# Hybrid mLSTM and gated short-convolution block with adaptive RMS norm

A Trainium2 kernel in Tile, and a series of changes to it. Each change is traced through the code, then its result is given.

The kernel walks a fixed list `UNITS` of 128 x 1024 weight blocks, loading each by DMA into `raw` and splitting it into an F32R head and a remainder, so that each large product is formed from three F32R matmuls. A second stream of `w_ada` pieces is reduced on VectorE into shift, scale and gate, and each group of four shift and scale pieces yields one block of the normalized input in `hH` and `hL`. `stream` fixes how pieces and weights interleave, and `advance(n + HD)` runs two units ahead of the matmuls. Evacuations follow the matmuls, while the mLSTM, convolution and gate work sits in a first-in first-out queue of fillers, one of which runs after each outer and inner unit. Large SBUF tags such as `s0` to `s7` and `cb` are reused by successive tiles, and the tile framework derives the waits for the tiles' data from the accesses in traced order.

## The reference

~~~python
import jax, jax.numpy as jnp
from jax import lax
import numpy as np
D_MODEL = 2048
BATCH = 1
SEQ = 256
DEPTH = 1
MLSTM_HEADS = 8
MLSTM_QK_DIM = 128
MLSTM_V_DIM = 256
MLSTM_QK_WIDTH = MLSTM_HEADS * MLSTM_QK_DIM
MLSTM_V_WIDTH = MLSTM_HEADS * MLSTM_V_DIM
CHUNK = 64
CONV_WIDTH = D_MODEL
CONV_GROUPS = 16
CONV_K = 3
EPS = 1e-6
SPLIT_WIDTHS = (
    MLSTM_QK_WIDTH, MLSTM_QK_WIDTH,
    MLSTM_V_WIDTH, MLSTM_V_WIDTH, MLSTM_V_WIDTH,
    MLSTM_HEADS, MLSTM_HEADS,
    CONV_WIDTH, CONV_WIDTH, CONV_WIDTH, CONV_WIDTH,
    D_MODEL, D_MODEL,
)
IN_WIDTH = sum(SPLIT_WIDTHS)
kernel_name = "hybrid_mlstm_shortconv_gated_block"
def _split_offsets():
    offs, acc = [], 0
    for w in SPLIT_WIDTHS:
        offs.append(acc)
        acc += w
    return offs
def rms_norm(x, w):
    xf = x.astype(jnp.float32)
    y = xf * lax.rsqrt(jnp.mean(xf * xf, axis=-1, keepdims=True) + EPS)
    return (y * w.astype(jnp.float32)).astype(x.dtype)
def mlstm_chunkwise(q, k, v, i_pre, f_pre):
    f32 = jnp.float32
    bsz, s, h, dk = q.shape
    dv = v.shape[-1]
    nc = s // CHUNK
    def to_chunks(t):
        t = t.astype(f32).reshape((bsz, nc, CHUNK, h) + t.shape[3:])
        return jnp.moveaxis(t, (1, 3), (0, 2))
    qc = to_chunks(q) * (dk ** -0.5)
    kc = to_chunks(k)
    vc = to_chunks(v)
    log_i = to_chunks(i_pre)
    log_f = to_chunks(jax.nn.log_sigmoid(f_pre.astype(f32)))
    causal = jnp.tril(jnp.ones((CHUNK, CHUNK), dtype=bool))
    def step(carry, inp):
        c_state, n_state, m_state = carry
        qb, kb, vb, li, lf = inp
        b = jnp.cumsum(lf, axis=-1)
        g = b[..., -1]
        d_intra = b[..., :, None] - b[..., None, :] + li[..., None, :]
        d_intra = jnp.where(causal, d_intra, -jnp.inf)
        d_inter = b + m_state[..., None]
        m_row = jnp.maximum(d_inter, jnp.max(d_intra, axis=-1))
        w_intra = jnp.exp(d_intra - m_row[..., None])
        w_inter = jnp.exp(d_inter - m_row)
        scores = jnp.einsum('bhld,bhsd->bhls', qb, kb) * w_intra
        num = jnp.einsum('bhls,bhsv->bhlv', scores, vb) \
            + w_inter[..., None] * jnp.einsum('bhld,bhdv->bhlv', qb, c_state)
        den = jnp.sum(scores, axis=-1) + w_inter * jnp.einsum('bhld,bhd->bhl', qb, n_state)
        h_out = num / jnp.maximum(jnp.abs(den), jnp.exp(-m_row))[..., None]
        d_state = g[..., None] - b + li
        m_new = jnp.maximum(g + m_state, jnp.max(d_state, axis=-1))
        ws = jnp.exp(d_state - m_new[..., None])
        keep = jnp.exp(g + m_state - m_new)
        c_new = keep[..., None, None] * c_state + jnp.einsum('bhs,bhsd,bhsv->bhdv', ws, kb, vb)
        n_new = keep[..., None] * n_state + jnp.einsum('bhs,bhsd->bhd', ws, kb)
        return (c_new, n_new, m_new), h_out
    init = (jnp.zeros((bsz, h, dk, dv), f32), jnp.zeros((bsz, h, dk), f32), jnp.zeros((bsz, h), f32))
    _, hs = lax.scan(step, init, (qc, kc, vc, log_i, log_f))
    hs = jnp.moveaxis(hs, (0, 2), (1, 3))
    return hs.reshape(bsz, s, h, dv)
def causal_depthwise_conv(u, w):
    ch = u.shape[-1]
    return lax.conv_general_dilated(
        u, w[:, None, :].astype(u.dtype), window_strides=(1,), padding=[(CONV_K - 1, 0)],
        dimension_numbers=('NWC', 'WIO', 'NWC'), feature_group_count=ch)
def setup_inputs(seed: int = 0) -> dict:
    key = jax.random.key(seed)
    ks = jax.random.split(key, 16)
    d = D_MODEL
    nrm = jax.random.normal
    x = nrm(ks[0], (BATCH, SEQ, d), jnp.float32)
    c = nrm(ks[1], (BATCH, d), jnp.float32)
    norm1_w = 1.0 + 0.05 * nrm(ks[2], (DEPTH, d), jnp.float32)
    w_ada = 0.3 * d ** -0.5 * nrm(ks[3], (DEPTH, d, 3 * d), jnp.float32)
    b_ada = 0.02 * nrm(ks[4], (DEPTH, 3 * d), jnp.float32)
    w_in = d ** -0.5 * nrm(ks[5], (DEPTH, d, IN_WIDTH), jnp.float32)
    b_in = 0.02 * nrm(ks[6], (DEPTH, IN_WIDTH), jnp.float32)
    offs = _split_offsets()
    f_off = offs[6]
    b_in = b_in.at[:, f_off:f_off + MLSTM_HEADS].add(jnp.linspace(3.0, 6.0, MLSTM_HEADS, dtype=jnp.float32))
    conv_w = CONV_K ** -0.5 * nrm(ks[7], (DEPTH, CONV_K, CONV_WIDTH), jnp.float32)
    headnorm_w = 1.0 + 0.05 * nrm(ks[8], (DEPTH, MLSTM_V_WIDTH), jnp.float32)
    w_proj_a = MLSTM_V_WIDTH ** -0.5 * nrm(ks[9], (DEPTH, MLSTM_V_WIDTH, d), jnp.float32)
    w_proj_b = CONV_WIDTH ** -0.5 * nrm(ks[10], (DEPTH, CONV_WIDTH, d), jnp.float32)
    w_out = d ** -0.5 * nrm(ks[11], (DEPTH, d, d), jnp.float32)
    normf_w = 1.0 + 0.05 * nrm(ks[12], (d,), jnp.float32)
    return {"x": x, "c": c, "norm1_w": norm1_w, "w_ada": w_ada, "b_ada": b_ada,
            "w_in": w_in, "b_in": b_in, "conv_w": conv_w, "headnorm_w": headnorm_w,
            "w_proj_a": w_proj_a, "w_proj_b": w_proj_b, "w_out": w_out, "normf_w": normf_w}
def reference(x, c, norm1_w, w_ada, b_ada, w_in, b_in, conv_w, headnorm_w,
              w_proj_a, w_proj_b, w_out, normf_w):
    bsz, s, d = x.shape
    offs = _split_offsets()
    split_points = offs[1:]
    c_act = jax.nn.silu(c)
    for l in range(DEPTH):
        mod = c_act @ w_ada[l] + b_ada[l]
        shift, scale, gate = jnp.split(mod, 3, axis=-1)
        h = rms_norm(x, norm1_w[l]) * (1.0 + scale[:, None, :]) + shift[:, None, :]
        proj = h @ w_in[l] + b_in[l]
        (q, k, v, o, z_a, i_pre, f_pre, u, b_gate, c_gate, z_b, g_a, g_b) = \
            jnp.split(proj, split_points, axis=-1)
        h_a = mlstm_chunkwise(
            q.reshape(bsz, s, MLSTM_HEADS, MLSTM_QK_DIM),
            k.reshape(bsz, s, MLSTM_HEADS, MLSTM_QK_DIM),
            v.reshape(bsz, s, MLSTM_HEADS, MLSTM_V_DIM),
            i_pre, f_pre)
        h_a = jax.nn.sigmoid(o.astype(jnp.float32)).reshape(bsz, s, MLSTM_HEADS, MLSTM_V_DIM) * h_a
        h_a = rms_norm(h_a, headnorm_w[l].reshape(MLSTM_HEADS, MLSTM_V_DIM))
        h_a = h_a.reshape(bsz, s, MLSTM_V_WIDTH).astype(x.dtype) * jax.nn.silu(z_a)
        y_a = h_a @ w_proj_a[l]
        h_b = b_gate * causal_depthwise_conv(c_gate * u, conv_w[l])
        y_b = (h_b * jax.nn.silu(z_b)) @ w_proj_b[l]
        merged = jax.nn.sigmoid(g_a) * y_a + jax.nn.sigmoid(g_b) * y_b
        x = x + gate[:, None, :] * (merged @ w_out[l])
    return rms_norm(x, normf_w)
_drawn_inputs = setup_inputs
def setup_inputs(seed=0):
    import zlib
    import numpy as np
    out = dict(_drawn_inputs(seed))
    spreads = {}
    factors = {'norm1_w': 5.51, 'b_ada': 4.959, 'headnorm_w': 200.0}
    for name, (base, spread) in spreads.items():
        noise = np.random.default_rng([zlib.crc32(name.encode()), seed]).standard_normal(out[name].shape)
        drawn = base * np.exp(spread * noise) if base else spread * noise
        out[name] = __import__('jax').numpy.asarray(drawn.astype(out[name].dtype))
    for name, factor in factors.items():
        out[name] = (out[name] * factor).astype(out[name].dtype)
    return out
~~~

## The kernel

This version passes the check below.

~~~python
from collections import deque
from contextlib import ExitStack
import concourse.bass as bass
import concourse.tile as tile
from concourse import mybir
from concourse._compat import with_exitstack
F32 = mybir.dt.float32
F32R = mybir.dt.float32r
AF = mybir.ActivationFunctionType
ALU = mybir.AluOpType
PSUM = bass.MemoryType.PSUM
S, D, NH, DK, DV = 256, 2048, 8, 128, 256
EPS = 1e-6
OFF = {"qk": 0, "v": 2048, "o": 4096, "z": 6144, "if": 8192, "u": 8208, "B": 10256, "C": 12304,
       "zb": 14352, "gA": 16400, "gB": 18448}
COLS = ["n1", "b_shift", "b_scale", "b_gate", "qk", "gA", "gB", "u", "B", "C", "zb", "cw0", "cw1", "cw2"]
COL = {n: 16 * i for i, n in enumerate(COLS)}
NCOL = 16 * len(COLS) + 1
ROWS = ["c", "v", "o", "z", "hn", "nf"]
SEGMENTS = [("qk", 0, 2), ("v", 0, 3), ("o", 0, 3), ("z", 0, 7), ("gA", 0, 11),
            ("qk", 2, 16), ("v", 3, 16), ("o", 3, 16), ("z", 7, 16), ("gA", 11, 16)]
ADA = (1, 0.84, 0.35)
FEATURE = ("qk", "gA")
KEEP = 4
WARM = (14, 0, 4, 12)
def units():
    for grp, k0, k1 in SEGMENTS:
        for k in range(k0, k1):
            for half in range(2):
                yield ("outer", grp, k, half)
    for i in range(2):
        yield ("if", "if", i, 0)
    for j in range(4):
        for i in range(8):
            yield ("inner", "gB", j, i)
    for j in range(4):
        for grp in ("u", "C", "B", "zb"):
            for i in range(8):
                yield ("inner", grp, j, i)
    for j in range(4):
        for grp in ("yA", "yB"):
            for i in range(8):
                yield ("inner", grp, j, i)
    for k in range(16):
        for half in range(2):
            yield ("out", "out", k, half)
UNITS = list(units())
@with_exitstack
def body(ctx: ExitStack, tc: tile.TileContext, wu, wa, xT_d, x_d, cols_d, rows_d, out_d):
    nc = tc.nc
    act, dve, pool, pe, sync = nc.scalar, nc.vector, nc.gpsimd, nc.tensor, nc.sync
    slots = ctx.enter_context(tc.tile_pool(name="slots", bufs=1))
    wp = ctx.enter_context(tc.tile_pool(name="wp", bufs=1))
    ps = ctx.enter_context(tc.tile_pool(name="ps", bufs=2, space=PSUM))
    ctx.enter_context(tc.manual_schedule())
    RAW, AB, HL, HD = 6, 4, 3, 2
    def slot(tag, shape, name, dt=F32):
        return slots.tile(shape, dt, name=name, tag=tag)
    def psum(tag, name):
        return ps.tile([128, 2, 512], F32, name=name, tag=tag)
    def bcast_row(name, lo=0, n=D):
        return bass.AP(tensor=rows_d.tensor, offset=rows_d.offset + ROWS.index(name) * D + lo, ap=[[0, 128], [1, n]])
    cols = slot("cols", [128, NCOL], "cols")
    ident = slot("ident", [128, 128], "ident")
    ones = slot("ones", [128, 128], "ones")
    eps_c = slot("eps", [128, 1], "eps_c")
    dummy = slot("dummy", [128, 1], "dummy")
    def col(name, i, n=1):
        return cols[:, COL[name] + i:COL[name] + i + n]
    c_b = slot("cb", [128, D], "c_b")
    xT = slot("s2", [128, 16, S], "xT")
    c_row = slot("s3", [128, D], "c_row")
    pool.memset(c_row, 0.0)
    act.dma_start(c_row[0:1, :], rows_d[ROWS.index("c"):ROWS.index("c") + 1, :])
    for i in range(4):
        sync.dma_start(xT[:, 4 * i:4 * i + 4, :], xT_d[:, 4 * i:4 * i + 4, :])
    sync.dma_start(cols, cols_d)
    dve.memset(ones, 1.0)
    dve.memset(eps_c, EPS)
    dve.memset(dummy, 1.0)
    pool.affine_select(ident, ones, pattern=[[-1, 128]], compare_op=ALU.is_equal, fill=0.0, base=0,
                       channel_multiplier=1)
    NU = len(UNITS)
    pieces = [(part, k, half) for k in range(16) for part in (1, 0) for half in range(2)]
    pieces += [(2, k, half) for k in range(16) for half in range(2)]
    stream = []
    at = [0.0] * 4
    for n in range(4, len(pieces)):
        at.append(ADA[0] if n == 4 else at[-1] + 1.0 / ADA[1 if pieces[n][0] < 2 else 2])
    nxt = 0
    for u in range(NU):
        need = 4 * (UNITS[u][2] + 1) if UNITS[u][0] == "outer" else 64
        while nxt < len(pieces) and (at[nxt] <= u or nxt < need):
            stream.append(("a", nxt))
            nxt += 1
        stream.append(("w", u))
    raw, head, rest, ada = {}, {}, {}, {}
    state = {"issued": 0, "done": 0, "w": 0, "a": 0}
    def issue():
        while state["issued"] < len(stream):
            what, n = stream[state["issued"]]
            if what == "w":
                if n >= state["w"] + RAW:
                    return
                raw[n] = wp.tile([128, 1024], F32, name=f"raw{n}", tag="raw", bufs=RAW)
                sync.dma_start(raw[n], wu[n])
            else:
                if n >= state["a"] + AB:
                    return
                ada[n] = wp.tile([128, 1024], F32, name=f"ada{n}", tag="ada", bufs=AB)
                part, k, half = pieces[n]
                sync.dma_start(ada[n], wa[part, k, half])
            state["issued"] += 1
    issue()
    act.activation(dummy, dummy, AF.Silu)
    warm = psum("a", "warm")
    def keep_warm(n):
        for _ in range(n):
            pe.matmul(warm[:, 0, 0:128], lhsT=ones, rhs=ones, start=True, stop=True)
    keep_warm(WARM[0])
    cps = []
    for i in range(2):
        cp = psum("g", f"c{i}")
        cps.append(cp)
        for b in range(2):
            lo = 1024 * i + 512 * b
            pe.matmul(cp[:, b, :], lhsT=ones, rhs=c_row[:, lo:lo + 512], start=True, stop=True)
    keep_warm(WARM[1])
    ssq = psum("a", "ssq")
    sqs = []
    def silu_c(j):
        act.activation(c_b[:, 1024 * j:1024 * j + 1024], cps[j].rearrange("p a n -> p (a n)"), AF.Silu)
    for i in range(4):
        sq = slot(f"s{4 + i}", [128, 4, S], f"sq{i}")
        sqs.append(sq)
        act.activation(sq, xT[:, 4 * i:4 * i + 4, :], AF.Square)
        if i == 2:
            silu_c(0)
        if i % 2 == 1:
            pool.tensor_tensor(sq, sq, sqs[i - 1], op=ALU.add)
            for b in range(4):
                pe.matmul(ssq[:, 0, 0:S], lhsT=ones, rhs=sq[:, b, :], start=(i == 1 and b == 0), stop=(i == 3 and b == 3))
            keep_warm(WARM[2] if i == 1 else 0)
    silu_c(1)
    act.activation(dummy, ones[:, 0:1], AF.Sqrt)
    std_b = slot("std", [128, S], "std_b")
    rstd_b = slot("rstd", [128, S], "rstd_b")
    act.activation(std_b, ssq[:, 0, 0:S], AF.Sqrt, bias=eps_c, scale=1.0 / D)
    act.activation(dummy, warm[:, 0, 0:1], AF.Copy)
    keep_warm(WARM[3])
    def x_norm():
        dve.reciprocal(rstd_b, std_b)
        dve.tensor_tensor(xT[:, 0, :], xT[:, 0, :], rstd_b, op=ALU.mult)
        for i in range(1, 16):
            pool.tensor_tensor(xT[:, i, :], xT[:, i, :], rstd_b, op=ALU.mult)
    bs1 = slot("bs1", [128, 16], "bs1")
    dve.tensor_scalar(bs1, cols[:, COL["b_scale"]:COL["b_scale"] + 16], 1.0, None, op0=ALU.add)
    hH = slot("s0", [128, 16, S], "hH", F32R)
    hL = slot("s1", [128, 16, S], "hL", F32R)
    acc = slot("acc", [128, 3, 16, 2], "acc")
    ab = slot("ab", [128, 2, 16], "ab")
    gate = slot("gate", [128, 16], "gate")
    def ada_piece(n):
        part, k, half = pieces[n]
        t = ada.pop(n)
        dve.scalar_tensor_tensor(t, t, 1.0, c_b[:, half * 1024:half * 1024 + 1024], op0=ALU.mult, op1=ALU.mult,
                                 accum_out=acc[:, part, k, half:half + 1])
        if part == 0 and half == 1:
            if k == 0:
                x_norm()
            a, b = ab[:, 0, k:k + 1], ab[:, 1, k:k + 1]
            dve.scalar_tensor_tensor(a, acc[:, 1, k, 0:1], bs1[:, k:k + 1], acc[:, 1, k, 1:2], op0=ALU.add, op1=ALU.add)
            dve.tensor_tensor(a, a, col("n1", k), op=ALU.mult)
            dve.scalar_tensor_tensor(b, acc[:, 0, k, 0:1], col("b_shift", k), acc[:, 0, k, 1:2], op0=ALU.add, op1=ALU.add)
            act.activation(hH[:, k, :], xT[:, k, :], AF.Identity, bias=b, scale=a)
            hk = wp.tile([128, S], F32, name=f"h{k}", tag="t1k", bufs=3)
            act.activation(hk, xT[:, k, :], AF.Identity, bias=b, scale=a)
            if k == 0:
                split_head(0)
            dve.tensor_tensor(hL[:, k, :], hk, hH[:, k, :].bitcast(F32), op=ALU.subtract)
        if n == len(pieces) - 1:
            dve.tensor_tensor(gate, acc[:, 2, :, 0], acc[:, 2, :, 1], op=ALU.add)
            dve.tensor_tensor(gate, gate, cols[:, COL["b_gate"]:COL["b_gate"] + 16], op=ALU.add)
    keepH, keepL = {}, {}
    def split_head(n):
        head[n] = wp.tile([128, 1024], F32R, name=f"wh{n}", tag="wh", bufs=HL)
        dve.tensor_copy(head[n], raw[n])
    def split(n):
        kind, grp, k, half = UNITS[n]
        if kind == "out" and k >= 16 - KEEP:
            i = (k - (16 - KEEP)) * 2 + half
            head[n], rest[n] = keepH[i], keepL[i]
        else:
            if n:
                head[n] = wp.tile([128, 1024], F32R, name=f"wh{n}", tag="wh", bufs=HL)
            rest[n] = wp.tile([128, 1024], F32R, name=f"wl{n}", tag="wl", bufs=HL)
        r = raw.pop(n)
        if n:
            act.activation(head[n], r, AF.Copy)
        dve.tensor_tensor(rest[n], r, head[n].bitcast(F32), op=ALU.subtract)
    def advance(upto):
        while state["done"] < len(stream):
            what, n = stream[state["done"]]
            if what == "w":
                if n > upto:
                    return
                split(n)
                state["w"] = n + 1
            else:
                ada_piece(n)
                state["a"] = n + 1
            state["done"] += 1
            issue()
    def mm_feature(tiles, w, j, sH, sL, k, first, last):
        wH, wL = w
        nb = 4 * len(tiles)
        passes = ((wH, sH, first, False), (wH, sL, False, False), (wL, sH, False, last))
        for w, h, st, en in passes:
            for b in range(nb):
                o = tiles[b // 4].rearrange("p a (b n) -> p (a b) n", b=2)[:, b % 4, :]
                pe.matmul(o, lhsT=w[:, j + 128 * b:j + 128 * b + 128], rhs=h[:, k, :], start=st and b % 2 == 0,
                          stop=en and b % 2 == 1, skip_group_check=True)
    def mm_token(o, w, c0, aH, aL, k, t, first, last, banks=(0, 1)):
        wH, wL = w
        ts = slice(128 * t, 128 * t + 128)
        for a, ww, st, en in ((aH, wH, first, False), (aH, wL, False, False), (aL, wH, False, last)):
            for b in banks:
                pe.matmul(o[:, b, :], lhsT=a[:, k, ts], rhs=ww[:, c0 + 512 * b:c0 + 512 * b + 512], start=st, stop=en,
                          skip_group_check=True)
    fillers = deque()
    zw_fillers = []
    def run_fillers(n):
        for _ in range(min(n, len(fillers))):
            fillers.popleft()()
    dest = {}
    visits = {}
    def outer_begin(grp):
        if grp not in dest:
            tag = {"qk": "s3", "v": "s4", "o": "s5", "z": "s6", "gA": "s7"}[grp]
            if grp == "v":
                dest[grp] = slot(tag, [128, 2, NH, DV + 1], "v_ext")
                dve.memset(dest[grp][:, :, :, DV:DV + 1], 1.0)
            elif grp in FEATURE:
                dest[grp] = slot(tag, [128, 16, S], grp)
            else:
                dest[grp] = slot(tag, [128, 2, D], grp)
        visits[grp] = visits.get(grp, 0) + 1
    def outer_evac(grp, half, tiles):
        d = dest[grp]
        for i, p in enumerate(tiles):
            if grp in FEATURE:
                b0 = half * 8 + 4 * i
                pv = p.rearrange("p a (b n) -> p (a b) n", b=2)
                if visits[grp] == 1:
                    act.activation(d[:, b0:b0 + 4, :], pv, AF.Copy)
                else:
                    dve.tensor_tensor(d[:, b0:b0 + 4, :], pv, d[:, b0:b0 + 4, :], op=ALU.add)
            else:
                if grp == "v":
                    dd = d[:, i, 4 * half:4 * half + 4, :DV]
                    pv = p.rearrange("p a (b n) -> p (a b) n", b=2)
                else:
                    dd = d[:, i, half * 1024:half * 1024 + 1024]
                    pv = p.rearrange("p a n -> p (a n)")
                if visits[grp] == 1:
                    act.activation(dd, pv, AF.Copy)
                else:
                    dve.tensor_tensor(dd, pv, dd, op=ALU.add)
    def row_op(grp, row, op):
        d = dest[grp]
        bcs = []
        def load():
            for half in range(2):
                bc = wp.tile([128, 1024], F32, name=f"{row}_{half}", tag="bc", bufs=2)
                sync.dma_start(bc, bcast_row(row, half * 1024, 1024))
                bcs.append(bc)
        def part(half, i):
            def go():
                if grp == "v":
                    dd, bb = d[:, i, 4 * half:4 * half + 4, :DV], bcs[half].rearrange("p (h n) -> p h n", h=4)
                else:
                    dd, bb = d[:, i, half * 1024:half * 1024 + 1024], bcs[half]
                dve.tensor_tensor(dd, dd, bb, op=op)
            return go
        return load, [part(half, i) for half in range(2) for i in range(2)]
    def activate(d, func):
        def part(i):
            return lambda: act.activation(d[:, i], d[:, i], func)
        return [part(i) for i in range(d.shape[1])]
    def idle():
        pass
    def outer_after(grp, last_visit):
        if not last_visit:
            return
        d = dest[grp]
        if grp in FEATURE:
            def biased(b):
                def go():
                    for i in (b, b + 1):
                        act.activation(d[:, i, :], d[:, i, :], AF.Sigmoid if grp == "gA" else AF.Identity, bias=col(grp, i))
                return go
            fillers.extend([biased(b) for b in range(0, 16, 2)])
            return
        load, parts = row_op(grp, grp, ALU.add)
        load()
        fillers.extend([idle] * 3)
        for f in parts:
            fillers.extend([f, idle])
        if grp == "o":
            fillers.extend(activate(d.rearrange("p t (a n) -> p (t a) n", a=2), AF.Sigmoid))
        elif grp == "z":
            fillers.extend(activate(d.rearrange("p t (a n) -> p (t a) n", a=2), AF.Silu))
            load, parts = row_op("z", "hn", ALU.mult)
            fillers.append(load)
            zw_fillers.extend(parts)
    ml = {}
    def gates_rows(pif):
        R = slot("cb", [NH, 8, S], "gate_rows")
        ml["R"] = R
        act.activation(R[:, 0, :], pif[0:NH, 0, :S], AF.Identity, bias=cols[0:NH, NCOL - 1:NCOL])
        act.activation(R[:, 1, :], pif[32:32 + NH, 0, :S], AF.Identity, bias=cols[32:32 + NH, NCOL - 1:NCOL])
    def gates_math():
        R = ml["R"]
        r = [R[:, i, :] for i in range(8)]
        def one():
            dve.tensor_scalar(r[2], r[1], -1.0, None, op0=ALU.mult)
            dve.tensor_tensor(r[3], r[1], r[2], op=ALU.max)
            act.activation(r[3], r[3], AF.Exp, scale=-1.0)
        def two():
            dve.tensor_scalar(r[4], r[3], 1.0, None, op0=ALU.add)
            act.activation(r[5], r[4], AF.Ln)
            dve.tensor_scalar(r[6], r[4], -1.0, None, op0=ALU.add)
            dve.tensor_tensor(r[6], r[3], r[6], op=ALU.subtract)
            dve.reciprocal(r[7], r[4])
        def three():
            dve.tensor_tensor(r[6], r[6], r[7], op=ALU.mult)
            dve.tensor_tensor(r[5], r[5], r[6], op=ALU.add)
            dve.scalar_tensor_tensor(r[1], r[1], 0.0, r[5], op0=ALU.min, op1=ALU.subtract)
            dve.memset(r[2], 0.0)
            dve.tensor_tensor_scan(r[3], r[1], r[2], 0.0, op0=ALU.add, op1=ALU.add)
        def four():
            dve.tensor_tensor(r[0], r[0], r[3], op=ALU.subtract)
            dve.tensor_tensor_scan(r[4], r[0], r[0], 0.0, op0=ALU.max, op1=ALU.max)
            dve.tensor_scalar(r[5], r[4], -1.0, None, op0=ALU.mult)
            dve.scalar_tensor_tensor(r[6], r[3], -1.0, r[4], op0=ALU.mult, op1=ALU.subtract)
        return [one, two, three, four]
    def gates_cols():
        R = ml["R"]
        pt = psum("a", "gates_t")
        for t in range(2):
            ts = slice(128 * t, 128 * t + 128)
            pe.transpose(pt[:, 0, t * 8:t * 8 + 8], R[:, 0, ts], ident[0:NH, 0:NH])
            pe.transpose(pt[:, 0, 16 + t * 8:24 + t * 8], R[:, 6, ts], ident[0:NH, 0:NH])
        gc = slot("gcols", [128, 2, 2, NH], "gcols")
        ml["a"], ml["enm"] = gc[:, 0], gc[:, 1]
        act.activation(gc[:, 0].rearrange("p t h -> p (t h)"), pt[:, 0, 0:16], AF.Copy)
        act.activation(gc[:, 1].rearrange("p t h -> p (t h)"), pt[:, 0, 16:32], AF.Exp)
        ml["ss"] = slot("ss", [128, 2, NH], "ss")
    def stage_a(h):
        qk = dest["qk"]
        p = psum("a", f"sc{h}")
        q, k = qk[:, h, :], qk[:, NH + h, :]
        pe.matmul(p[:, 0, 0:256], lhsT=k[:, 0:128], rhs=q, start=True, stop=False, skip_group_check=True)
        pe.matmul(p[:, 0, 256:384], lhsT=k[:, 128:256], rhs=q[:, 128:256], start=False, stop=True, skip_group_check=True)
        pe.matmul(p[:, 1, 0:256], lhsT=ident[0:NH, h:h + 1].to_broadcast([NH, 128]), rhs=ml["R"][:, 5, :],
                  start=True, stop=True)
        ml["p", h] = p
    def stage_b(h):
        p = ml.pop(("p", h))
        d = wp.tile([128, 3, 128], F32, name=f"d{h}", tag="dmat", bufs=3)
        df = d.rearrange("p a n -> p (a n)")
        for lo, hi, t in ((0, 256, 0), (256, 384, 1)):
            dve.tensor_scalar(df[:, lo:hi], p[:, 1, 128 * t:256], ml["a"][:, t, h:h + 1], 0.0, op0=ALU.add, op1=ALU.min)
        act.activation(df, df, AF.Exp)
        pool.affine_select(d[:, 0:3:2, :], d[:, 0:3:2, :], pattern=[[0, 2], [1, 128]], compare_op=ALU.is_ge,
                           fill=0.0, base=0, channel_multiplier=-1)
        dve.scalar_tensor_tensor(df, p[:, 0, 0:384], DK ** -0.5, df, op0=ALU.mult, op1=ALU.mult)
        ml["d", h] = d
    def stage_c(h):
        d = ml.pop(("d", h))
        v = dest["v"]
        p = psum("a", f"num{h}")
        n = DV + 1
        pe.matmul(p[:, 0, :n], lhsT=d[:, 0, :], rhs=v[:, 0, h, :], start=True, stop=True)
        pe.matmul(p[:, 1, :n], lhsT=d[:, 1, :], rhs=v[:, 0, h, :], start=True, stop=False)
        pe.matmul(p[:, 1, :n], lhsT=d[:, 2, :], rhs=v[:, 1, h, :], start=False, stop=True)
        ml["n", h] = p
    def stage_d(h):
        p = ml.pop(("n", h))
        o = dest["o"]
        dn = wp.tile([128, 2, 1], F32, name=f"dn{h}", tag="dn", bufs=2)
        den = p[:, :, DV:DV + 1]
        act.activation(dn, den, AF.Abs)
        dve.tensor_tensor(dn, dn, ml["enm"][:, :, h:h + 1], op=ALU.max)
        dve.reciprocal(dn, dn)
        for t in range(2):
            ov = o[:, t, h * DV:h * DV + DV]
            dve.scalar_tensor_tensor(ov, p[:, t, :DV], dn[:, t, :], ov, op0=ALU.mult, op1=ALU.mult)
            junk = wp.tile([128, S], F32, name=f"junk{h}{t}", tag="t1k", bufs=3)
            act.activation(junk, ov, AF.Square, accum_out=ml["ss"][:, t, h:h + 1])
    def stage_e():
        ss = ml["ss"]
        act.activation(ss, ss, AF.Sqrt, bias=eps_c, scale=1.0 / DV)
        dve.reciprocal(ss, ss)
    def stage_y(h):
        o, z, ss = dest["o"], dest["z"], ml["ss"]
        for t in range(2):
            c = slice(h * DV, h * DV + DV)
            dve.scalar_tensor_tensor(o[:, t, c], o[:, t, c], ss[:, t, h:h + 1], z[:, t, c], op0=ALU.mult, op1=ALU.mult)
    def stage_t(i):
        o = dest["o"]
        if i == 0:
            ml["haH"] = slot("s3", [128, 16, S], "haH", F32R)
            ml["haL"] = slot("s4", [128, 16, S], "haL", F32R)
        p = psum("a", f"yt{i}")
        pv = p.rearrange("p a (b n) -> p (a b) n", b=2)
        for b in range(4):
            for t in range(2):
                kb = 4 * i + b
                pe.transpose(pv[:, b, 128 * t:128 * t + 128], o[:, t, 128 * kb:128 * kb + 128], ident)
        hh, ll = ml["haH"][:, 4 * i:4 * i + 4, :], ml["haL"][:, 4 * i:4 * i + 4, :]
        act.activation(hh, pv, AF.Copy)
        dve.tensor_tensor(ll, pv, hh.bitcast(F32), op=ALU.subtract)
        if i == 3:
            ml["x"] = slot("s5", [128, 2, D], "x_res")
            sync.dma_start(ml["x"], x_d.rearrange("(t p) d -> p t d", p=128))
    def queue_mlstm():
        n = NH
        fillers.extend(gates_math())
        fillers.extend(zw_fillers)
        fillers.append(gates_cols)
        for i in range(n + 3):
            def step(i=i):
                if 0 <= i - 3 < n:
                    stage_d(i - 3)
                if 0 <= i - 2 < n:
                    stage_c(i - 2)
                if 0 <= i - 1 < n:
                    stage_b(i - 1)
                if i < n:
                    stage_a(i)
            fillers.append(step)
        fillers.append(stage_e)
        for h in range(NH):
            fillers.append(lambda h=h: stage_y(h))
        for i in range(4):
            fillers.append(lambda i=i: stage_t(i))
    hb = {}
    def operands(grp):
        if grp == "yA":
            return ml["haH"], ml["haL"]
        if grp == "yB":
            return hb["H"], hb["L"]
        return hH, hL
    def inner_evac(grp, j, p):
        pv = p.rearrange("p a (b n) -> p (a b) n", b=2)
        blocks = [4 * j + b for b in range(4)]
        js = slice(4 * j, 4 * j + 4)
        if grp == "gB":
            g = wp.tile([128, 4, S], F32, name=f"gB{j}", tag="ada", bufs=AB)
            hb["g", j] = g
            for b in range(4):
                act.activation(g[:, b, :], pv[:, b, :], AF.Identity, bias=col("gB", blocks[b]))
        elif grp == "u":
            if j == 0:
                hb["cv"] = slot("cb", [128, 2, 4, S], "conv_tmp")
            u = hb["cv"][:, 0]
            for b in range(4):
                act.activation(u[:, b, :], pv[:, b, :], AF.Identity, bias=col("u", blocks[b]))
        elif grp == "C":
            cu = wp.tile([128, 4, S + 2], F32, name=f"cu{j}", tag="bc", bufs=2)
            u, y = hb["cv"][:, 0], hb["cv"][:, 1]
            pool.memset(cu[:, :, 0:2], 0.0)
            for b in range(4):
                dve.scalar_tensor_tensor(cu[:, b, 2:], pv[:, b, :], col("C", blocks[b]), u[:, b, :],
                                         op0=ALU.add, op1=ALU.mult)
            def conv(b):
                def go():
                    dve.tensor_scalar(y[:, b, :], cu[:, b, 0:S], col("cw0", blocks[b]), None, op0=ALU.mult)
                    dve.scalar_tensor_tensor(y[:, b, :], cu[:, b, 1:S + 1], col("cw1", blocks[b]), y[:, b, :],
                                             op0=ALU.mult, op1=ALU.add)
                    dve.scalar_tensor_tensor(y[:, b, :], cu[:, b, 2:S + 2], col("cw2", blocks[b]), y[:, b, :],
                                             op0=ALU.mult, op1=ALU.add)
                return go
            fillers.extend([conv(b) for b in range(4)])
        elif grp == "B":
            y = hb["cv"][:, 1]
            for b in range(4):
                dve.scalar_tensor_tensor(y[:, b, :], pv[:, b, :], col("B", blocks[b]), y[:, b, :],
                                         op0=ALU.add, op1=ALU.mult)
        elif grp == "zb":
            sz, y = hb["cv"][:, 0], hb["cv"][:, 1]
            for b in range(4):
                act.activation(sz[:, b, :], pv[:, b, :], AF.Silu, bias=col("zb", blocks[b]))
            if j == 0:
                hb["H"] = slot("s2", [128, 16, S], "hbH", F32R)
                hb["L"] = slot("s6", [128, 16, S], "hbL", F32R)
            def one():
                dve.tensor_tensor(y, y, sz, op=ALU.mult)
            def two():
                act.activation(hb["H"][:, js, :], y, AF.Copy)
                dve.tensor_tensor(hb["L"][:, js, :], y, hb["H"][:, js, :].bitcast(F32), op=ALU.subtract)
            fillers.extend([one, two])
        elif grp == "yA":
            g = dest["gA"][:, js, :]
            dve.tensor_tensor(g, pv, g, op=ALU.mult)
        elif grp == "yB":
            g = hb["g", j]
            dve.tensor_tensor(g, pv, g, op=ALU.mult)
            if j == 0:
                hb["mH"] = slot("s0", [128, 16, S], "mH", F32R)
                hb["mL"] = slot("s1", [128, 16, S], "mL", F32R)
            a = dest["gA"][:, js, :]
            def merge():
                dve.tensor_tensor(g, g, a, op=ALU.add)
            def merge_split():
                act.activation(hb["mH"][:, js, :], g, AF.Copy)
                dve.tensor_tensor(hb["mL"][:, js, :], g, hb["mH"][:, js, :].bitcast(F32), op=ALU.subtract)
            if j < 3:
                fillers.extend([merge, merge_split])
            else:
                merge()
                merge_split()
    fin = {}
    def out_prepare():
        for i, tag in enumerate(("s2", "s6")):
            t = slot(tag, [128, 4, 1024], f"keepH{i}", F32R)
            for b in range(4):
                keepH[4 * i + b] = t[:, b, :]
        for i, tag in enumerate(("s3", "s4")):
            t = slot(tag, [128, 4, 1024], f"keepL{i}", F32R)
            for b in range(4):
                keepL[4 * i + b] = t[:, b, :]
    def gate_broadcast():
        dgs = []
        def diag(i):
            def go():
                if i == 0:
                    fin["gate_b"] = slot("cb", [128, D], "gate_b")
                for b in range(4):
                    dg = wp.tile([128, 128], F32, name=f"dg{i}{b}", tag="dg", bufs=4)
                    dgs.append(dg)
                    dve.tensor_scalar(dg, ident, gate[:, 4 * i + b:4 * i + b + 1], None, op0=ALU.mult)
            return go
        def mult(i):
            def go():
                p = psum("a", f"gate{i}")
                for b in range(4):
                    pe.matmul(p[:, 0, 128 * b:128 * b + 128], lhsT=ones, rhs=dgs[4 * i + b], start=(b == 0), stop=(b == 3),
                              skip_group_check=True)
                act.activation(fin["gate_b"][:, 512 * i:512 * i + 512], p[:, 0, :], AF.Copy)
            return go
        return [f for i in range(4) for f in (diag(i), idle, mult(i))]
    def norm_weights():
        for i in range(2):
            fin["nf", i] = wp.tile([128, 1024], F32, name=f"nf{i}", tag="ada", bufs=AB)
            sync.dma_start(fin["nf", i], bcast_row("nf", 1024 * i, 1024))
    def out_evac(t, c, p):
        if "r" not in fin:
            fin["r"] = slot("s7", [128, 2, D], "r")
            fin["ss"] = slot("fss", [128, 2, 4], "fss")
            fin["tot"] = slot("tot", [128, 2, 1], "tot")
        cs = slice(512 * c, 512 * c + 512)
        r, x = fin["r"][:, t, cs], ml["x"][:, t, cs]
        dve.tensor_tensor(r, p, fin["gate_b"][:, cs], op=ALU.mult)
        dve.tensor_tensor(r, r, x, op=ALU.add)
        act.activation(x, r, AF.Square, accum_out=fin["ss"][:, t, c:c + 1])
        pool.tensor_tensor(r, r, fin["nf", c // 2][:, 512 * (c % 2):512 * (c % 2) + 512], op=ALU.mult)
    def out_finish(t):
        tot = fin["tot"][:, t, :]
        dve.tensor_reduce(tot, fin["ss"][:, t, :], axis=mybir.AxisListType.X, op=ALU.add)
        act.activation(tot, tot, AF.Sqrt, bias=eps_c, scale=1.0 / D)
        dve.reciprocal(tot, tot)
        for c in range(4):
            cs = slice(512 * c, 512 * c + 512)
            if c % 2 == 0:
                dve.tensor_scalar(fin["r"][:, t, cs], fin["r"][:, t, cs], tot, None, op0=ALU.mult)
            else:
                act.activation(fin["r"][:, t, cs], fin["r"][:, t, cs], AF.Copy, scale=tot)
            sync.dma_start(out_d[128 * t:128 * t + 128, cs], fin["r"][:, t, cs])
    cur = {}
    n_visits = {}
    for g, _, _ in SEGMENTS:
        n_visits[g] = n_visits.get(g, 0) + 1
    for n, (kind, grp, k, half) in enumerate(UNITS):
        if kind == "out" and k == 0 and half == 0:
            run_fillers(len(fillers))
            norm_weights()
        if kind == "out" and n + HD >= NU - 2 * KEEP and not keepH:
            out_prepare()
        advance(n + HD)
        if kind == "outer":
            seg = next(s for s in SEGMENTS if s[0] == grp and s[1] <= k < s[2])
            first, last = k == seg[1], k == seg[2] - 1
            if first:
                if half == 0:
                    outer_begin(grp)
                tag = "ga"[half]
                cur[half] = [psum(tag, f"{grp}{k}{half}{i}") for i in range(2)]
            w = (head.pop(n), rest.pop(n))
            if grp in FEATURE:
                mm_feature(cur[half], w, 0, hH, hL, k, first, last)
            else:
                for t in range(2):
                    mm_token(cur[half][t], w, 0, hH, hL, k, t, first, last)
            if last:
                outer_evac(grp, half, cur[half])
                if half == 1:
                    outer_after(grp, visits[grp] == n_visits[grp])
            run_fillers(1)
        elif kind == "if":
            w = (head.pop(n), rest.pop(n))
            if k == 0:
                cur["if"] = psum("g", "if")
            o = cur["if"][:, 0, :S]
            for b in range(8):
                kk = 8 * k + b
                c = slice(128 * b, 128 * b + 128)
                pe.matmul(o, lhsT=w[0][:, c], rhs=hH[:, kk, :], start=(kk == 0), stop=False)
                pe.matmul(o, lhsT=w[0][:, c], rhs=hL[:, kk, :], start=False, stop=False)
                pe.matmul(o, lhsT=w[1][:, c], rhs=hH[:, kk, :], start=False, stop=(kk == 15))
            if k == 1:
                gates_rows(cur["if"])
                queue_mlstm()
        elif kind == "inner":
            if half == 0:
                cur["g"] = psum("g", f"{grp}{k}")
            w = (head.pop(n), rest.pop(n))
            sH, sL = operands(grp)
            mm_feature([cur["g"]], w, 0, sH, sL, 2 * half, half == 0, False)
            mm_feature([cur["g"]], w, 512, sH, sL, 2 * half + 1, False, half == 7)
            if half == 7:
                inner_evac(grp, k, cur["g"])
                if grp == "gB" and k == 3:
                    for j in range(4):
                        gv = hb["g", j].rearrange("p a n -> p (a n)")
                        fillers.append(lambda gv=gv: act.activation(gv, gv, AF.Sigmoid))
                if grp == "yA" and k == 2:
                    fillers.extend(gate_broadcast())
            run_fillers(1)
        else:
            if k == 0:
                for t in range(2):
                    cur[t, half] = psum("ga"[t], f"out{t}{half}")
            w = (head[n], rest[n])
            kept = k >= 16 - KEEP
            mm_token(cur[0, half], w, 0, hb["mH"], hb["mL"], k, 0, k == 0, k == 15)
            if kept:
                if k == 15:
                    for b in range(2):
                        out_evac(0, 2 * half + b, cur[0, half][:, b, :])
            else:
                mm_token(cur[1, half], w, 0, hb["mH"], hb["mL"], k, 1, k == 0, False)
                head.pop(n)
                rest.pop(n)
    for c in (0, 2, 1, 3):
        half, b = divmod(c, 2)
        for k in range(16 - KEEP, 16):
            n = NU - 2 * (16 - k) + half
            mm_token(cur[1, half], (head[n], rest[n]), 0, hb["mH"], hb["mL"], k, 1, False, k == 15, banks=(b,))
        out_evac(1, c, cur[1, half][:, b, :])
        if c == 0:
            out_finish(0)
    out_finish(1)
def kernel(**inputs):
    import numpy as np
    import concourse.bacc as _bacc
    import concourse.tile as _tile
    from concourse.bass_utils import run_bass_kernel_spmd as _run
    a = {k: np.asarray(v) for k, v in inputs.items()}
    w_in, wpa, wpb, w_out = a["w_in"][0], a["w_proj_a"][0], a["w_proj_b"][0], a["w_out"][0]
    b_in = a["b_in"][0]
    w_if = np.zeros((D, 128), w_in.dtype)
    w_if[:, 0:NH] = w_in[:, OFF["if"]:OFF["if"] + NH]
    w_if[:, 32:32 + NH] = w_in[:, OFF["if"] + NH:OFF["if"] + 2 * NH]
    def unit(kind, grp, k, half):
        if kind == "outer":
            c = OFF[grp] + 1024 * half
            return w_in[128 * k:128 * k + 128, c:c + 1024]
        if kind == "out":
            return w_out[128 * k:128 * k + 128, 1024 * half:1024 * half + 1024]
        if kind == "if":
            return w_if[1024 * k:1024 * k + 1024].reshape(8, 128, 128).transpose(1, 0, 2).reshape(128, 1024)
        src, c = {"yA": (wpa, 0), "yB": (wpb, 0)}.get(grp, (w_in, OFF.get(grp)))
        blk = src[256 * half:256 * half + 256, c + 512 * k:c + 512 * k + 512]
        return blk.reshape(2, 128, 512).transpose(1, 0, 2).reshape(128, 1024)
    wu = np.stack([unit(*u) for u in UNITS])
    wa = np.ascontiguousarray(a["w_ada"][0].T).reshape(3, 16, 128, 2, 1024).transpose(0, 1, 3, 2, 4)
    x = a["x"][0]
    xT = np.ascontiguousarray(x.T).reshape(16, 128, S).transpose(1, 0, 2)
    def c16(v):
        return v.reshape(-1, 128).T
    b_ada = a["b_ada"][0]
    parts = {"n1": a["norm1_w"][0], "b_shift": b_ada[0:D], "b_scale": b_ada[D:2 * D], "b_gate": b_ada[2 * D:],
             "cw0": a["conv_w"][0, 0], "cw1": a["conv_w"][0, 1], "cw2": a["conv_w"][0, 2]}
    bif = np.zeros((128, 1), b_in.dtype)
    bif[0:NH, 0] = b_in[OFF["if"]:OFF["if"] + NH]
    bif[32:32 + NH, 0] = b_in[OFF["if"] + NH:OFF["if"] + 2 * NH]
    cols = np.concatenate([c16(parts[n] if n in parts else b_in[OFF[n]:OFF[n] + D]) for n in COLS] + [bif], axis=1)
    rows = np.stack([a["c"][0], b_in[OFF["v"]:OFF["v"] + D], b_in[OFF["o"]:OFF["o"] + D],
                     b_in[OFF["z"]:OFF["z"] + D], a["headnorm_w"][0], a["normf_w"]])
    arrays = {"wu": wu, "wa": wa, "xT": xT, "x": x, "cols": cols, "rows": rows}
    arrays = {k: np.ascontiguousarray(v) for k, v in arrays.items()}
    nc = _bacc.Bacc("TRN2", target_bir_lowering=False, num_devices=1, dynamic_dma_scratch_size=1024)
    aps = [nc.dram_tensor(k, v.shape, mybir.dt.from_np(v.dtype), kind="ExternalInput").ap() for k, v in arrays.items()]
    aps.append(nc.dram_tensor("out", (S, D), F32, kind="ExternalOutput").ap())
    with _tile.TileContext(nc) as tc:
        body(tc, *aps)
    r = _run(nc, [arrays], core_ids=[0])
    return r.results[0]["out"].reshape(1, S, D)
~~~

## The check

Each version is built for the chip and then run in the instruction-level simulator with its race detector on. The run must end, and the outputs must be finite and agree with the reference within bounds. A version can fail by a data race (a PSUM bank conflict among them), a semaphore race, a deadlock, NaN or inf, wrong values, a read of memory that it has not written, or a refusal by the build. The simulator fills memory that was never written with NaN and refuses most reads of bytes that still belong to an earlier tile. Tile gives a tile its slot at its first write; tiles of one tag take their slots in the order in which the code first writes them, while other ready work may be reordered; a deadlock over slots is found when the kernel is built.

## Change 1, to the kernel above

~~~diff
--- before.py
+++ after.py
@@ -252,7 +252,8 @@
                 b0 = half * 8 + 4 * i
                 pv = p.rearrange("p a (b n) -> p (a b) n", b=2)
                 if visits[grp] == 1:
-                    act.activation(d[:, b0:b0 + 4, :], pv, AF.Copy)
+                    for b in range(4):
+                        act.activation(d[:, b0 + b, :], pv[:, b, :], AF.Identity, bias=col(grp, b0 + b))
                 else:
                     dve.tensor_tensor(d[:, b0:b0 + 4, :], pv, d[:, b0:b0 + 4, :], op=ALU.add)
             else:
@@ -293,19 +294,14 @@
         if not last_visit:
             return
         d = dest[grp]
-        if grp in FEATURE:
-            def biased(b):
-                def go():
-                    for i in (b, b + 1):
-                        act.activation(d[:, i, :], d[:, i, :], AF.Sigmoid if grp == "gA" else AF.Identity, bias=col(grp, i))
-                return go
-            fillers.extend([biased(b) for b in range(0, 16, 2)])
+        if grp == "gA":
+            fillers.extend(activate(d.rearrange("p (a b) n -> p a (b n)", b=4), AF.Sigmoid))
+            return
+        if grp == "qk":
             return
         load, parts = row_op(grp, grp, ALU.add)
         load()
-        fillers.extend([idle] * 3)
-        for f in parts:
-            fillers.extend([f, idle])
+        fillers.extend([idle] * 3 + parts)
         if grp == "o":
             fillers.extend(activate(d.rearrange("p t (a n) -> p (t a) n", a=2), AF.Sigmoid))
         elif grp == "z":
@@ -531,26 +527,19 @@
             t = slot(tag, [128, 4, 1024], f"keepL{i}", F32R)
             for b in range(4):
                 keepL[4 * i + b] = t[:, b, :]
-    def gate_broadcast():
-        dgs = []
-        def diag(i):
-            def go():
-                if i == 0:
-                    fin["gate_b"] = slot("cb", [128, D], "gate_b")
-                for b in range(4):
-                    dg = wp.tile([128, 128], F32, name=f"dg{i}{b}", tag="dg", bufs=4)
-                    dgs.append(dg)
-                    dve.tensor_scalar(dg, ident, gate[:, 4 * i + b:4 * i + b + 1], None, op0=ALU.mult)
-            return go
-        def mult(i):
-            def go():
-                p = psum("a", f"gate{i}")
-                for b in range(4):
-                    pe.matmul(p[:, 0, 128 * b:128 * b + 128], lhsT=ones, rhs=dgs[4 * i + b], start=(b == 0), stop=(b == 3),
-                              skip_group_check=True)
-                act.activation(fin["gate_b"][:, 512 * i:512 * i + 512], p[:, 0, :], AF.Copy)
-            return go
-        return [f for i in range(4) for f in (diag(i), idle, mult(i))]
+    def gate_broadcast(i):
+        def go():
+            if i == 0:
+                fin["gate_b"] = slot("cb", [128, D], "gate_b")
+            p = psum("a", f"gate{i}")
+            pf = p.rearrange("p a n -> p (a n)")
+            for b in range(8):
+                dg = wp.tile([128, 128], F32, name=f"dg{i}{b}", tag="dg", bufs=4)
+                dve.tensor_scalar(dg, ident, gate[:, 8 * i + b:8 * i + b + 1], None, op0=ALU.mult)
+                pe.matmul(pf[:, 128 * b:128 * b + 128], lhsT=ones, rhs=dg, start=(b % 4 == 0), stop=(b % 4 == 3),
+                          skip_group_check=True)
+            act.activation(fin["gate_b"][:, 1024 * i:1024 * i + 1024], pf, AF.Copy)
+        return go
     def norm_weights():
         for i in range(2):
             fin["nf", i] = wp.tile([128, 1024], F32, name=f"nf{i}", tag="ada", bufs=AB)
@@ -636,7 +625,7 @@
                         gv = hb["g", j].rearrange("p a n -> p (a n)")
                         fillers.append(lambda gv=gv: act.activation(gv, gv, AF.Sigmoid))
                 if grp == "yA" and k == 2:
-                    fillers.extend(gate_broadcast())
+                    fillers.extend([gate_broadcast(0), gate_broadcast(1)])
             run_fillers(1)
         else:
             if k == 0:
~~~

The change folds the qk and gA biases into the first PSUM evacuation, removes idle fillers, widens the gA sigmoid, and builds gate_b in two fillers of eight diagonals instead of four sets of four. Two things are to be checked: whether each dg tile is read by its matmul before its slot is rewritten, and whether outer_evac adds each feature bias exactly once over a group's two visits.

Each `dg` has one writer, `dve.tensor_scalar(dg, ident, ...)`, and one reader, the `pe.matmul` right after it. With `bufs=4` the tile of b = 4 takes the slot of b = 0, whose matmul is already traced. VectorE therefore waits on an earlier matmul, which itself waits on its own earlier write and on other work traced before it, so no slot is rewritten unread and no circle forms. Blocks 8 * i + b run from 0 to 15, each at column 128 times its number. `start` holds at b = 0 and 4, once per 512-column bank. The Trainium skill's PSUM page says such a matmul clears the whole bank's bits, so the next three blocks overwrite.

`outer_begin` raises `visits[grp]` once per segment, and qk and gA have two segments each. On visit 1, b0 is 0, 4, 8 and 12 and b runs from 0 to 3, so each of 16 blocks gets `col(grp, b0 + b)` once. Visit 2 takes the `dve.tensor_tensor` add without a bias. Then qk returns, and gA's four Sigmoid passes carry none.

Verdict: it passes the check.

Result: the version passed the check.

## Change 2, on top of change 1

~~~diff
--- before.py
+++ after.py
@@ -17,9 +17,9 @@
 COL = {n: 16 * i for i, n in enumerate(COLS)}
 NCOL = 16 * len(COLS) + 1
 ROWS = ["c", "v", "o", "z", "hn", "nf"]
-SEGMENTS = [("qk", 0, 2), ("v", 0, 3), ("o", 0, 3), ("z", 0, 7), ("gA", 0, 11),
-            ("qk", 2, 16), ("v", 3, 16), ("o", 3, 16), ("z", 7, 16), ("gA", 11, 16)]
-ADA = (1, 0.84, 0.35)
+SEGMENTS = [("qk", 0, 7), ("v", 0, 3), ("o", 0, 4), ("z", 0, 6), ("gA", 0, 11),
+            ("qk", 7, 16), ("v", 3, 16), ("o", 4, 16), ("z", 6, 16), ("gA", 11, 16)]
+ADA = (2.5, 0.74, 0.4)
 FEATURE = ("qk", "gA")
 KEEP = 4
 WARM = (14, 0, 4, 12)
~~~

The change moves the split points of the qk, o and z segments in SEGMENTS and sets new pacing numbers in ADA for the w_ada pieces. Two things are to be checked: whether stream places the pieces so that hH[:, k, :] and hL[:, k, :] are written before the first matmul that reads them, and whether each group's two segments cover every k from 0 to 15 exactly once.

The pieces of block k are numbers 4k to 4k + 3, and the fourth, with part 0 and half 1, writes `hH[:, k, :]` and `hL[:, k, :]`. An outer unit u of that k has `need` = 4 * (k + 1), so all four stand in `stream` before `("w", u)`, whatever `at` says. Unit 2 (qk, k = 1) shows it: `at[7]` is 2.5 + 3 / 0.74 = 6.55, but `need` = 8 pulls piece 7 in front of `("w", 2)`. Iteration 0 calls `advance(2)`, which runs through `("w", 2)`, so the writes are traced before unit 2's matmuls and the framework makes TensorE wait for them. Units after the outer ones have `need` = 64, which covers k = 15. For the gate pieces, `at[95]` is 2.5 + 59 / 0.74 + 32 / 0.4 = 162.23, so the last piece stands before `("w", 163)` and runs in unit 160's `advance(162)`, before `gates_rows` takes tag `cb` from `c_b`.

The pairs are qk 0 to 7 and 7 to 16, v split at 3, o at 4, z at 6 and gA at 11. Ends are exclusive, so every k occurs once per group and half, and `next(...)` finds one segment. The first visit copies, with the bias for qk and gA, and the second adds, giving the full sum over 16 blocks.

Verdict: it passes the check.

Result: the version passed the check.

## Change 3, on top of change 2

~~~diff
--- before.py
+++ after.py
@@ -70,7 +70,7 @@
     c_b = slot("cb", [128, D], "c_b")
     xT = slot("s2", [128, 16, S], "xT")
     c_row = slot("s3", [128, D], "c_row")
-    pool.memset(c_row, 0.0)
+    dve.memset(c_row, 0.0)
     act.dma_start(c_row[0:1, :], rows_d[ROWS.index("c"):ROWS.index("c") + 1, :])
     for i in range(4):
         sync.dma_start(xT[:, 4 * i:4 * i + 4, :], xT_d[:, 4 * i:4 * i + 4, :])
@@ -89,8 +89,7 @@
         at.append(ADA[0] if n == 4 else at[-1] + 1.0 / ADA[1 if pieces[n][0] < 2 else 2])
     nxt = 0
     for u in range(NU):
-        need = 4 * (UNITS[u][2] + 1) if UNITS[u][0] == "outer" else 64
-        while nxt < len(pieces) and (at[nxt] <= u or nxt < need):
+        while nxt < len(pieces) and at[nxt] <= u:
             stream.append(("a", nxt))
             nxt += 1
         stream.append(("w", u))
~~~

The change moves the clearing of c_row from pool to dve and places the w_ada pieces in stream by the at schedule alone, without the need bound. Two things are to be checked: whether the c_row memset is ordered before the DMA into row 0 and the ones matmuls, and whether hH[:, k, :] and hL[:, k, :] are written before the outer matmuls of that k.

`dve.memset(c_row, 0.0)` writes all 128 rows, `act.dma_start` then writes row 0, and the `cp` matmuls read every row. All three touch one tile and are traced in that order, so the framework orders them across the queues. The move to VectorE leaves that place correct.

Without `need`, piece n is placed before `("w", u)` at the first u that is not below `at[n]`. From `ADA`, `at[4]` is 2.5 and each of the next three steps adds 1 / 0.74, giving 3.85, 5.20 and 6.55 for pieces 5, 6 and 7. Piece 7, the one that writes `hH[:, 1, :]`, stands before `("w", 7)`.

Unit 2 is qk with k = 1. Its `advance(4)` stops at `("w", 5)`, having run pieces 0 to 5 only. `mm_feature` then starts with the pass on `sH`, reading `hH[:, 1, :]`, while only `hH[:, 0, :]` exists. `hH` is the first tile of tag `s0`, so those bytes were never written. Piece 7 is reached in unit 4's `advance(6)`, after units 2 and 3 have read the block.

Verdict: it reads memory that it has not written, or goes out of bounds.

Result: the version read memory that it had not written, or went out of bounds.

~~~text
RuntimeError: Attempt to read data for sbuf tensor hH_165 (id: 28) accessed memory that's uninitialized
~~~

## Change 4, on top of change 1

~~~diff
--- before.py
+++ after.py
@@ -17,9 +17,9 @@
 COL = {n: 16 * i for i, n in enumerate(COLS)}
 NCOL = 16 * len(COLS) + 1
 ROWS = ["c", "v", "o", "z", "hn", "nf"]
-SEGMENTS = [("qk", 0, 2), ("v", 0, 3), ("o", 0, 3), ("z", 0, 7), ("gA", 0, 11),
-            ("qk", 2, 16), ("v", 3, 16), ("o", 3, 16), ("z", 7, 16), ("gA", 11, 16)]
-ADA = (1, 0.84, 0.35)
+SEGMENTS = [("qk", 0, 2), ("v", 0, 3), ("o", 0, 5), ("z", 0, 8), ("gA", 0, 13),
+            ("qk", 2, 16), ("v", 3, 16), ("o", 5, 16), ("z", 8, 16), ("gA", 13, 16)]
+ADA = (0.0, 0.8, 0.4)
 FEATURE = ("qk", "gA")
 KEEP = 4
 WARM = (14, 0, 4, 12)
~~~

The change moves the split points of the o, z and gA segments in SEGMENTS and sets ADA to (0.0, 0.8, 0.4), so a fifth w_ada piece precedes unit 0 in stream. Two things are to be checked: whether raw[0] has been issued when ada_piece calls split_head(0), and whether hH[:, k, :] is written before the first matmul that reads it under the new segments.

`at[4]` is 0.0, so `stream` begins with pieces 0 to 4 and then `("w", 0)`. The first `issue()` loads pieces 0 to 3 and returns at piece 4, because 4 >= 0 + `AB`; `raw[0]` does not exist yet. In `advance(2)`, piece 0 is handled first, `state["a"]` becomes 1, and the next `issue()` loads piece 4, `raw[0]` and `raw[1]`. `split_head(0)` is called from piece 3, three pieces later, so `raw[0]` is there. Its DMA follows that of piece 4, which needs the slot of piece 0, whose VectorE read is already traced; no circle forms.

Block k is written by piece 4k + 3, and `need` = 4 * (k + 1) puts that piece before `("w", u)` for every outer unit u of that k. Unit 18 is o with k = 4: `at[19]` is 15 * 1.25 = 18.75, and `need` = 20 pulls piece 19 in front of `("w", 18)`. `advance(n + HD)` reaches that entry in iteration 16, before unit 18's matmuls read `hH[:, 4, :]`. The same bound holds under the splits at 5, 8 and 13. The last gate piece has `at[95]` = 59 * 1.25 + 32 * 2.5 = 153.75, so it is run well before unit 161, where `gates_rows` takes tag `cb` from `c_b`.

Verdict: it passes the check.

Result: the version passed the check.
